# Sharing the late one-hot building between the Vector and Scalar engines in the PEER gate-spreading loop

A Trainium2 kernel in raw Bass, reviewed for correctness before it was run.

## The reference

~~~python
import math
import jax
import jax.numpy as jnp
from jax import lax
import numpy as np
D_MODEL = 1024
BATCH = 1
SEQ = 512
DEPTH = 1
ATTN_HEADS = 8
HEAD_DIM = 64
ATTN_WIDTH = ATTN_HEADS * HEAD_DIM
MOBA_BLOCK = 256
MOBA_TOPK = 3
MOBA_QCHUNK = 128
REL_BUCKETS = 32
REL_MAX_DISTANCE = 2048
GMLP_WIDTH = D_MODEL // 2
GMLP_GROUPS = 8
GMLP_GROUP_DIM = GMLP_WIDTH // GMLP_GROUPS
GMLP_CHUNK = 128
PEER_HEADS = 8
PEER_NKEYS = 128
PEER_EXPERTS = PEER_NKEYS * PEER_NKEYS
PEER_QDIM = 128
PEER_HALF = PEER_QDIM // 2
PEER_TOPK = 16
PEER_TOKCHUNK = 128
IN_WIDTH = 3 * ATTN_WIDTH + 2 * GMLP_WIDTH + 2 * D_MODEL
NORM_EPS = 1e-6
NEG_INF = -1e30
kernel_name = "hybrid_moba_gmlp_peer_block"
def rms_norm(x, g):
    xf = x.astype(jnp.float32)
    y = xf * lax.rsqrt(jnp.mean(xf * xf, axis=-1, keepdims=True) + NORM_EPS)
    return (y * g.astype(jnp.float32)).astype(x.dtype)
def layer_norm(x, g, b):
    xf = x.astype(jnp.float32)
    mu = jnp.mean(xf, axis=-1, keepdims=True)
    xc = xf - mu
    var = jnp.mean(xc * xc, axis=-1, keepdims=True)
    y = xc * lax.rsqrt(var + NORM_EPS) * g.astype(jnp.float32) + b.astype(jnp.float32)
    return y.astype(x.dtype)
def t5_bucket(rel):
    max_exact = REL_BUCKETS // 2
    n = jnp.maximum(rel, 0)
    nf = jnp.maximum(n, max_exact).astype(jnp.float32)
    large = max_exact + (jnp.log(nf / max_exact) / math.log(REL_MAX_DISTANCE / max_exact)
                         * (REL_BUCKETS - max_exact)).astype(jnp.int32)
    large = jnp.minimum(large, REL_BUCKETS - 1)
    return jnp.where(n < max_exact, n, large)
def moba_attention(q, k, v, rel_bias):
    B, S, H, dh = q.shape
    nb = -(-S // MOBA_BLOCK)
    pad = nb * MOBA_BLOCK - S
    q = q.transpose(0, 2, 1, 3)
    k = jnp.pad(k.transpose(0, 2, 1, 3), ((0, 0), (0, 0), (0, pad), (0, 0)))
    v = jnp.pad(v.transpose(0, 2, 1, 3), ((0, 0), (0, 0), (0, pad), (0, 0)))
    kb = k.reshape(B, H, nb, MOBA_BLOCK, dh)
    vb = v.reshape(B, H, nb, MOBA_BLOCK, dh)
    scale = dh ** -0.5
    q_blk = jnp.arange(S) // MOBA_BLOCK
    n_slots = min(MOBA_TOPK, nb - 1)
    if n_slots > 0:
        k_mean = jnp.mean(kb.astype(jnp.float32), axis=3)
        score = jnp.einsum('bhsd,bhnd->bhsn', q.astype(jnp.float32), k_mean)
        fully_past = jnp.arange(nb)[None, :] < q_blk[:, None]
        score = jnp.where(fully_past, score, NEG_INF)
        _, sel = lax.top_k(score, n_slots)
    else:
        sel = jnp.zeros((B, H, S, 0), jnp.int32)
    sel_valid = jnp.arange(n_slots)[None, :] < q_blk[:, None]
    nc = S // MOBA_QCHUNK
    q_c = q.reshape(B, H, nc, MOBA_QCHUNK, dh).transpose(2, 0, 1, 3, 4)
    sel_c = sel.reshape(B, H, nc, MOBA_QCHUNK, n_slots).transpose(2, 0, 1, 3, 4)
    valid_c = sel_valid.reshape(nc, MOBA_QCHUNK, n_slots)
    rb = rel_bias.T.astype(jnp.float32)
    b_ix = jnp.arange(B)[:, None, None]
    h_ix = jnp.arange(H)[None, :, None]
    offs = jnp.arange(MOBA_BLOCK)
    def one_chunk(args):
        qc, selc, validc, ci = args
        q_pos = ci * MOBA_QCHUNK + jnp.arange(MOBA_QCHUNK)
        own = (ci * MOBA_QCHUNK) // MOBA_BLOCK
        k_own = lax.dynamic_index_in_dim(kb, own, axis=2, keepdims=False)
        v_own = lax.dynamic_index_in_dim(vb, own, axis=2, keepdims=False)
        rel = q_pos[:, None] - (own * MOBA_BLOCK + offs)[None, :]
        lg = (jnp.einsum('bhqd,bhkd->bhqk', qc, k_own).astype(jnp.float32) * scale
              + rb[:, t5_bucket(rel)])
        logits = [jnp.where(rel >= 0, lg, NEG_INF)]
        for j in range(n_slots):
            idx = selc[..., j]
            k_j = kb[b_ix, h_ix, idx]
            rel_j = q_pos[:, None] - (idx[..., None] * MOBA_BLOCK + offs)
            lg = (jnp.einsum('bhqd,bhqkd->bhqk', qc, k_j).astype(jnp.float32) * scale
                  + rb[h_ix[..., None], t5_bucket(rel_j)])
            logits.append(jnp.where(validc[:, j][:, None], lg, NEG_INF))
        p = jax.nn.softmax(jnp.concatenate(logits, axis=-1), axis=-1).astype(vb.dtype)
        out = jnp.einsum('bhqk,bhkd->bhqd', p[..., :MOBA_BLOCK], v_own)
        for j in range(n_slots):
            v_j = vb[b_ix, h_ix, selc[..., j]]
            out = out + jnp.einsum('bhqk,bhqkd->bhqd',
                                   p[..., (j + 1) * MOBA_BLOCK:(j + 2) * MOBA_BLOCK], v_j)
        return out
    out = lax.map(one_chunk, (q_c, sel_c, valid_c, jnp.arange(nc)))
    return out.transpose(1, 0, 3, 2, 4).reshape(B, S, H * dh)
def spatial_gating(z_u, z_v, ln_g, ln_b, w_s, b_s):
    B, S, _ = z_u.shape
    u = jax.nn.gelu(z_u)
    v = layer_norm(jax.nn.gelu(z_v), ln_g, ln_b)
    nch = S // GMLP_CHUNK
    vc = v.reshape(B, nch, GMLP_CHUNK, GMLP_GROUPS, GMLP_GROUP_DIM)
    causal = jnp.tril(jnp.ones((GMLP_CHUNK, GMLP_CHUNK), dtype=bool))
    w = jnp.where(causal, w_s, jnp.zeros((), w_s.dtype)).astype(v.dtype)
    mixed = jnp.einsum('gts,bnsgc->bntgc', w, vc) + b_s.T[:, :, None].astype(v.dtype)
    return u * mixed.reshape(B, S, GMLP_WIDTH)
def token_mixing(h, w_in, gmlp_ln_g, gmlp_ln_b, gmlp_w_s, gmlp_b_s, rel_bias,
                 w_branch_attn, w_branch_gmlp, w_out):
    B, S, _ = h.shape
    proj = h @ w_in
    a3 = 3 * ATTN_WIDTH
    cuts = [ATTN_WIDTH, 2 * ATTN_WIDTH, a3, a3 + GMLP_WIDTH, a3 + 2 * GMLP_WIDTH,
            a3 + 2 * GMLP_WIDTH + D_MODEL]
    q, k, v, z_u, z_v, g_attn, g_gmlp = jnp.split(proj, cuts, axis=-1)
    heads = (B, S, ATTN_HEADS, HEAD_DIM)
    y_attn = moba_attention(q.reshape(heads), k.reshape(heads), v.reshape(heads), rel_bias)
    y_gmlp = spatial_gating(z_u, z_v, gmlp_ln_g, gmlp_ln_b, gmlp_w_s, gmlp_b_s)
    merged = (jax.nn.sigmoid(g_attn) * (y_attn @ w_branch_attn)
              + jax.nn.sigmoid(g_gmlp) * (y_gmlp @ w_branch_gmlp))
    return merged @ w_out
def peer_ffn(h, w_query, sub_keys, expert_u, expert_v):
    B, S, D = h.shape
    T = B * S
    x = h.reshape(T, D)
    q = (x @ w_query).reshape(T, PEER_HEADS, 2, PEER_HALF).astype(jnp.float32)
    sk = sub_keys.astype(jnp.float32)
    s1 = jnp.einsum('thd,kd->thk', q[:, :, 0], sk[0])
    s2 = jnp.einsum('thd,kd->thk', q[:, :, 1], sk[1])
    v1, i1 = lax.top_k(s1, PEER_TOPK)
    v2, i2 = lax.top_k(s2, PEER_TOPK)
    cand = (v1[..., :, None] + v2[..., None, :]).reshape(T, PEER_HEADS, PEER_TOPK * PEER_TOPK)
    sc, flat = lax.top_k(cand, PEER_TOPK)
    e = (jnp.take_along_axis(i1, flat // PEER_TOPK, axis=-1) * PEER_NKEYS
         + jnp.take_along_axis(i2, flat % PEER_TOPK, axis=-1))
    g = jax.nn.softmax(sc, axis=-1).astype(h.dtype)
    nchunk = T // PEER_TOKCHUNK
    def one_chunk(args):
        xc, ec, gc = args
        u = expert_u[ec]
        a = jax.nn.gelu(jnp.einsum('cd,chkd->chk', xc, u))
        return jnp.einsum('chk,chkd->cd', gc * a, expert_v[ec])
    out = lax.map(one_chunk, (x.reshape(nchunk, PEER_TOKCHUNK, D),
                              e.reshape(nchunk, PEER_TOKCHUNK, PEER_HEADS, PEER_TOPK),
                              g.reshape(nchunk, PEER_TOKCHUNK, PEER_HEADS, PEER_TOPK)))
    return out.reshape(B, S, D)
def setup_inputs(seed: int = 0) -> dict:
    key = jax.random.key(seed)
    ks = jax.random.split(key, 24)
    f32 = jnp.float32
    L = DEPTH
    def nrm(k, shape, scale):
        return jax.random.normal(k, shape, f32) * scale
    return {
        "x": nrm(ks[0], (BATCH, SEQ, D_MODEL), 1.0),
        "c": nrm(ks[1], (BATCH, D_MODEL), 1.0),
        "ada_w": nrm(ks[2], (L, D_MODEL, 6 * D_MODEL), 0.5 * D_MODEL ** -0.5),
        "ada_b": nrm(ks[3], (L, 6 * D_MODEL), 0.02),
        "pre_g1": 1.0 + nrm(ks[4], (L, D_MODEL), 0.02),
        "post_g1": 1.0 + nrm(ks[5], (L, D_MODEL), 0.02),
        "w_in": nrm(ks[6], (L, D_MODEL, IN_WIDTH), D_MODEL ** -0.5),
        "gmlp_ln_g": 1.0 + nrm(ks[7], (L, GMLP_WIDTH), 0.02),
        "gmlp_ln_b": nrm(ks[8], (L, GMLP_WIDTH), 0.02),
        "gmlp_w_s": nrm(ks[9], (L, GMLP_GROUPS, GMLP_CHUNK, GMLP_CHUNK), GMLP_CHUNK ** -0.5),
        "gmlp_b_s": 1.0 + nrm(ks[10], (L, GMLP_GROUPS, GMLP_CHUNK), 0.02),
        "rel_bias": nrm(ks[11], (REL_BUCKETS, ATTN_HEADS), 0.5),
        "w_branch_attn": nrm(ks[12], (L, ATTN_WIDTH, D_MODEL), ATTN_WIDTH ** -0.5),
        "w_branch_gmlp": nrm(ks[13], (L, GMLP_WIDTH, D_MODEL), GMLP_WIDTH ** -0.5),
        "w_out": nrm(ks[14], (L, D_MODEL, D_MODEL), D_MODEL ** -0.5),
        "pre_g2": 1.0 + nrm(ks[15], (L, D_MODEL), 0.02),
        "post_g2": 1.0 + nrm(ks[16], (L, D_MODEL), 0.02),
        "peer_w_query": nrm(ks[17], (L, D_MODEL, PEER_HEADS * PEER_QDIM), D_MODEL ** -0.5),
        "peer_sub_keys": nrm(ks[18], (L, 2, PEER_NKEYS, PEER_HALF), PEER_HALF ** -0.5),
        "peer_u": nrm(ks[19], (L, PEER_EXPERTS, D_MODEL), D_MODEL ** -0.5),
        "peer_v": nrm(ks[20], (L, PEER_EXPERTS, D_MODEL), D_MODEL ** -0.5),
    }
def reference(x, c, ada_w, ada_b, pre_g1, post_g1, w_in, gmlp_ln_g, gmlp_ln_b,
              gmlp_w_s, gmlp_b_s, rel_bias, w_branch_attn, w_branch_gmlp, w_out,
              pre_g2, post_g2, peer_w_query, peer_sub_keys, peer_u, peer_v):
    cond = jax.nn.silu(c)
    for l in range(DEPTH):
        mod = cond @ ada_w[l] + ada_b[l]
        sh1, sc1, gt1, sh2, sc2, gt2 = jnp.split(mod[:, None, :], 6, axis=-1)
        h = rms_norm(x, pre_g1[l]) * (1.0 + sc1) + sh1
        y = token_mixing(h, w_in[l], gmlp_ln_g[l], gmlp_ln_b[l], gmlp_w_s[l], gmlp_b_s[l],
                         rel_bias, w_branch_attn[l], w_branch_gmlp[l], w_out[l])
        x = x + gt1 * rms_norm(y, post_g1[l])
        h = rms_norm(x, pre_g2[l]) * (1.0 + sc2) + sh2
        y = peer_ffn(h, peer_w_query[l], peer_sub_keys[l], peer_u[l], peer_v[l])
        x = x + gt2 * rms_norm(y, post_g2[l])
    return x
_drawn_inputs = setup_inputs
def setup_inputs(seed=0):
    import zlib
    import numpy as np
    out = dict(_drawn_inputs(seed))
    spreads = {}
    factors = {'gmlp_ln_g': 3.466, 'gmlp_ln_b': 3.648, 'gmlp_b_s': 2.87, 'post_g2': 8.0}
    for name, (base, spread) in spreads.items():
        noise = np.random.default_rng([zlib.crc32(name.encode()), seed]).standard_normal(out[name].shape)
        drawn = base * np.exp(spread * noise) if base else spread * noise
        out[name] = jnp.asarray(drawn.astype(out[name].dtype))
    for name, factor in factors.items():
        out[name] = (out[name] * factor).astype(out[name].dtype)
    return out
~~~

## The kernel before

This version passed the check below.

Parts that the change does not touch are left out, as marked.

~~~python
from contextlib import ExitStack
import math
import numpy as np
import concourse.bass as bass
from concourse import mybir
P = 128
D = 1024
S = 512
NT = S // P
KD = D // P
HALF = 512
H, DH = 8, 64
AW = H * DH
GW = D // 2
G, GD = 8, 64
BUCKETS, MAX_DIST = 32, 2048
PH, NK, QD = 8, 128, 128
TOPK = 16
EPS = 1e-6
NEG = -1e30
LOWEST = -3.0e38
F32 = mybir.dt.float32
F32R = mybir.dt.float32r
U32 = mybir.dt.uint32
ALU = mybir.AluOpType
ACT = mybir.ActivationFunctionType
AX = mybir.AxisListType.X
N_ADA, N_IN = 6 * D // HALF, (3 * AW + 2 * GW + 2 * D) // HALF
ADA_FIRST = 4
BLOCKS = [("in", b) for b in range(N_IN)] + [(kind, b) for kind in ("branch", "out") for b in range(2)]
BLOCK_NO = {block: n + ADA_FIRST - 1 for n, block in enumerate(BLOCKS)}
BLOCK_NO |= {("ada", b): b for b in range(ADA_FIRST - 1)}
RING = 3
GRP, XGRP = 4, 2
EXTRA = (1, 3)
PART = 3
ROWS = GRP + XGRP
DT = NT - 1
EX = P // 2
DS = DT * P - EX
STEP = 4
N_STEP = NK // STEP
CORNER = 4
CANDS = CORNER * TOPK + (TOPK - CORNER) * CORNER
EARLY = 32
OWN, SPLIT = NT - 1, NT - 2
POOL_ROWS = 2
SLICES = [(0, 8), (8, 64), (64, NK)]
def bucket_onehot():
    n = (S - 1) - np.arange(2 * S)
    exact = BUCKETS // 2
    nf = np.maximum(n, exact).astype(np.float32)
    large = exact + (np.log(nf / np.float32(exact)) / np.float32(math.log(MAX_DIST / exact))
                     * np.float32(BUCKETS - exact)).astype(np.int32)
    b = np.where(n < exact, n, np.minimum(large, BUCKETS - 1))
    hot = (np.arange(BUCKETS)[:, None] == b[None, :]) & (n >= 0)[None, :]
    return np.concatenate([hot, (n < 0)[None, :]]).astype(np.float32)
GATE_BLK = 5
def gate_jobs(a, b):
    return [("in", GATE_BLK + n // 4, n % 4) for n in range(a, b)]
def in_and_ada(n):
    jobs = [("in", n // 2, 2 * (n % 2) + i) for i in range(2)]
    if ADA_FIRST + n < N_ADA:
        jobs += [("ada", ADA_FIRST + n)]
    if n == 1:
        jobs += [("bt", h) for h in range(H)]
    return jobs
def gates_before(h):
    at = 4 + 2 * h if h < 4 else 8 + h
    return gate_jobs(at, at + 1)
def gates_behind(h):
    return gate_jobs(5 + 2 * h, 6 + 2 * h) if h < 4 else []
JOBS = {}
for _names in (
# ... lines 75 to 93 left out
BESIDE = [job for t in range(2, NT) for job in [("pq", t, f) for f in range(2)] + [("sc", t, q) for q in range(4)]] \
    + [("kT", t) for t in range(1, DT)]
PLACES, _used = {}, [0] * 8
for _job in list(JOBS) + BESIDE:
    JOBS.setdefault(_job, len(JOBS))
    _bank = JOBS[_job] % 8 if _job not in BESIDE else BESIDE.index(_job) % 6
    PLACES[_job] = (_bank, _used[_bank])
    _used[_bank] += 1
NORMS = [(0, t) for t in range(NT)] + [(1, 0), (1, 1), (2, 0), (2, 1), (1, 2), (1, 3), (2, 2), (2, 3)]
NORM_NO = {norm: n + 1 for n, norm in enumerate(NORMS)}
def build(nc, x, c, ada_w, ada_b, rows_g, w_in, ln_gb, w_s, b_s, rel, w_branch, w_out, w_query, keys,
  u_exp, u_by_key, v_exp, hot, ident_in, anti_in, out):
    bias_dram = nc.dram_tensor("bias_scratch", [H, 2 * S], F32, kind="Internal").ap()
    ctx = ExitStack()
    with ctx:
        def sb(name, shape, dt=F32):
            return ctx.enter_context(nc.sbuf_tensor(name, shape, dt))
        def sem(name):
            return ctx.enter_context(nc.semaphore(name))
        base_byte = -(-nc.sbuf_base // 64) * 64
        def at(name, kb, shape, dt=F32):
            t = nc.alloc_sbuf_tensor_at(name, shape, dt, offset=base_byte + int(kb * 1024))
            return t[tuple(slice(None) for _ in shape)]
# ... lines 117 to 149 left out
        pqT = at("pqT", 24, [P, PH, P])
        acc0 = at("acc0", 28, [P, D])
        skb = at("skb", 32, [P, 2 * NK])
        junk2 = at("junk2", 87.5, [P, D])
        picks = [at(f"picks{t}", kb, [P, 3, P]) for t, kb in enumerate((99.5, 101, 177, 175.5))]
        h2T = at("h2T", 119.5, [P, KD, S])
        wq = at("wq", 135.5, [P, 2, KD, HALF])
# ... lines 157 to 162 left out
        starts = at("starts", 102.5, [P, P])
        expd = [at(f"expd{e}", kb, [P, P]) for e, kb in enumerate((91.5, 103, 108.5, 109))]
        h2 = [at(f"h2_{t}", kb, [P, D]) for t, kb in enumerate((183.5, 187.5, 183.5))] + [h2_own]
        scores = at("scores", 191.5, [P, 2, PH, 2 * NK])
        early, late = (at(f"lists{e}", kb, [P, 1280]) for e, kb in enumerate((92, 103.5)))
        def places_of(t):
            m = early if t == 0 else late
            return (m[:, 0:384].bitcast(U32).rearrange("p (n h k) -> p n h k", n=3, h=PH),
                    m[:, 384:768].rearrange("p (n h k) -> p n (h k)", n=3, h=PH),
                    m[:, 768:1024].rearrange("p (a s) -> p a s", a=2),
                    m[:, 1024:1280].rearrange("p (n k) -> p n k", n=2 * PH))
        iota_f = small[:, 224:240]
        esum, einv = small[:, 240:248], small[:, 248:256]
        split_at = 183.5
        h2_hi = at("h2_hi", split_at, [P, KD, DS], F32R)
        h2_lo = at("h2_lo", split_at + 10, [P, KD, DS], F32R)
        picksT = at("picksT", 178.5, [P, 3, DS])
        h2x = at("h2x", 203.5, [P, D])
        idx_by = at("idx_by", 182.25, [P, NK // GRP, ROWS], U32)
        ex_picks = at("ex_picks", 183, [P, 2, EX])
        gate_by = at("gate_by", 175.5, [P, NK // GRP, ROWS])
        first_hot1 = [at(f"first_hot1_{r}", kb, [P, 4, P]) for r, kb in enumerate((109.5, 111.5))]
        first_hot2 = [at(f"first_hot2_{r}", kb, [P, 4, P]) for r, kb in enumerate((113.5, 115.5))]
        apart = at("apart", 117.5, [P, 4, P])
        hot1 = [at(f"hot1_{r}", kb, [P, 4, P]) for r, kb in enumerate((163.5, 165.5, 167.5, 169.5))]
        hot2 = [at(f"hot2_{r}", kb, [P, 4, P]) for r, kb in enumerate((24, 26, 171.5, 32))]
        lane_i = at("lane_i", 174.5, [P, P], mybir.dt.int32)
        lane = at("lane", 175, [P, P])
        staged = [at("staged0", 35.5, [P, NK, P]), at("staged1", 99.5, [P, NK, P]), at("staged2", 67.5, [P, NK, EX])]
        u_raw = at("u_raw", 99.5, [P, STEP, KD, P])
        v_raw = at("v_raw", 115.5, [P, STEP, D])
        w_row = at("w_row", 131.5, [P, STEP, DS])
        u_hi = at("u_hi", 137.5, [P, 2, KD, P], F32R)
        u_lo = at("u_lo", 145.5, [P, 2, KD, P], F32R)
        v_hi = at("v_hi", 153.5, [P, 2, D], F32R)
        v_lo = at("v_lo", 161.5, [P, 2, D], F32R)
        gel = at("gel", 169.5, [P, 2, DS])
        gated = at("gated", 172.5, [P, 2, DS])
        g_both = at("g_both", 177, [P, 2, DS, 2], F32R)
        u_rows = at("u_rows", 35.5, [P, ROWS, D])
        v_rows = at("v_rows", 59.5, [P, ROWS, D])
        acc_x = at("acc_x", 24, [P, D])
        fold = at("fold", 83.5, [P, 2, EX])
        y_out = at("y_out", 99.5, [P, DT, D])
        y_parts = at("y_parts", 111.5, [P, D])
# ... lines 208 to 212 left out
        def y_bank(t, f):
            return (banks[2 * t + f] if t < DT - 1 else banks[6 + f])[:, :]
        def mod(row):
            return gate2[:, :] if row == 5 else mods5[:, row, :]
        def cols(a, n=1):
            return small[:, a:a + n]
        sumsq, ms, rstd = (lambda k, t: cols(4 * k + t)), (lambda k, t: cols(16 + 4 * k + t)), \
            (lambda k, t: cols(32 + 4 * k + t))
        mhalf = cols(48)
        one = cols(49)
        four_picks = small[:, 216:224].rearrange("p (a j) -> p a j", a=2)
        bs = cols(52, G)
# ... lines 225 to 234 left out
        banks = [ctx.enter_context(nc.psum_tensor(f"bank{i}", [P, HALF], F32)) for i in range(8)]
# ... lines 236 to 292 left out
        w_dram = nc.dram_tensor("w_scratch", [P, NK, DS], F32, kind="Internal").ap()
        DS_GROUPS = P // 4
        ALL_GROUPS = DS // 4
# ... lines 296 to 324 left out
        def _(sp):
# ... lines 326 to 380 left out
            def load_gates(q, b):
                sp.dma_start(w_row[:, q], w_rows[b]).then_inc(w_row_in[q], 16)
            def store_gates(t, lo, hi, signal):
                sp.wait_ge(w_staged, min(DS_GROUPS * (t + 1), ALL_GROUPS))
                n = min(P, DS - t * P)
                sp.dma_start(w_dram[:, lo:hi, t * P:t * P + n], staged[t][:, lo:hi, 0:n]).then_inc(signal, 16)
            sp.wait_ge(scores_read, NT)
            for half in range(2):
# ... lines 389 to 421 left out
            sp.wait_ge(out_ready, 1)
            sp.dma_start(out[0, OWN * P:(OWN + 1) * P, :], acc0).then_inc(out_stored, 16)
            for t in range(DT):
                for f in range(2):
# ... lines 426 to 430 left out
        def _(pool):
            chain = [0]
            def link(ins):
                chain[0] += 1
                ins.then_inc(pool_chain, 1)
# ... lines 436 to 462 left out
            for k, t in NORMS[NT:2 * NT]:
                norm(k, t)
            pool.memset(one, 1.0).then_inc(pool_const, 1)
            link(pool.iota(lane_i, pattern=[[1, P]], base=0, channel_multiplier=0))
            pool.tensor_copy(lane, lane_i).then_inc(pool_const, 1)
            for k, t in NORMS[2 * NT:3 * NT]:
                norm(k, t)
# ... lines 470 to 481 left out
            def gather_v(n, part):
                gather(n, part, v_exp, v_rows, idx_v, idx_v_set, v_rows_in)
            def gate_rows(n, g, to, token, some):
                slots = 2 if len(some) == 4 else 4
                if not isinstance(g, int) or g >= 2:
                    pool.wait_ge(w_full, g - (slots - 1))
                    pool.nop().then_inc(pool_passed, 1)
                if not isinstance(n, int) or n:
                    pool.wait_ge(hot2_pool, n)
                    pool.nop().then_inc(pool_passed, 1)
                four = slice(token, token + 4) if isinstance(token, int) else bass.ds(token, 4)
                pool.tensor_copy(four_picks, picksT[:, 1:3, four]).then_inc(picks_copied, 1)
                pool.wait_ge(picks_copied, n + 1)
                pool.nop().then_inc(pool_passed, 1)
# ... lines 496 to 539 left out
        def _(pe):
# ... lines 541 to 661 left out
            def match_keys(t):
                stored(pe, ("pq", t, 0), ("pq", t, 1))
                for q in range(4):
                    o = start("sc", t, q)
                    for e in range(2):
                        last = pe.matmul(o[:, e * 256:(e + 1) * 256], pqT[:, 2 * q + e, :], skb,
                                         start=True, stop=True)
                    full(last, "sc", t, q)
            def picks_across(t):
# ... lines 671 to 681 left out
            h2_across(3)
            stored(pe, *[j for j in JOBS if j not in BESIDE and JOBS[j] >= JOBS["h2T", 3, 1] - 7])
            def spread(g, place, ones, gates):
                if isinstance(g, int):
                    if g >= 2:
                        pe.wait_ge(w_staged, g - 1)
                else:
                    pe.wait_ge(w_staged, g - 1)
                for j in range(4):
                    last = pe.matmul(banks[6 + place % 2][:, j * P:(j + 1) * P], ones[:, j], gates[:, j],
                                     start=True, stop=True)
                last.then_inc(w_full, 1)
            for g in range(EARLY):
                pe.wait_ge(hot1_act, g + 1)
                pe.wait_ge(hot2_pool, g + 1)
                spread(g, g, first_hot1[g % 2], first_hot2[g % 2])
                t, n = 2 + g // (PH + 1), g % (PH + 1)
                if t < NT:
                    if n < PH:
                        query(t, n)
                    else:
                        match_keys(t)
            pe.wait_ge(w_staged, EARLY)
            picks_across(1)
            picks_across(2)
            stored(pe, ("kT", 1), ("kT", 2))
            with pe.Fori(EARLY // 4, ALL_GROUPS // 4) as m:
                for q in range(4):
                    pe.wait_ge(hots_dve, m * 4 + (q - (EARLY - 1)))
                    if q % 2 == 1:
                        pe.wait_ge(hot2_pool, m * 2 + (EARLY // 2 + q // 2 + 1))
                    spread(m * 4 + q, q, hot1[q], hot2[q])
            def first(j, r):
                pe.wait_ge(u_lo_done, j + 1)
                if not isinstance(j, int) or j >= 2:
                    pe.wait_ge(gel_done, j - 1)
                o = banks[6 + r][:, 0:DS]
                for k in range(KD):
                    pe.matmul(o, u_hi[:, r, k], h2_hi[:, k], start=(k == 0), stop=False)
                    pe.matmul(o, u_hi[:, r, k], h2_lo[:, k], start=False, stop=False)
                    last = pe.matmul(o, u_lo[:, r, k], h2_hi[:, k], start=False, stop=(k == KD - 1))
                last.then_inc(a_full, 1)
            def second(j, r):
                pe.wait_ge(v_lo_done, j + 1)
                pe.wait_ge(g_lo_done, j + 1)
                is_first, is_last = (isinstance(j, int) and j == n for n in (0, NK - 1))
                both = g_both[:, r, DS - EX:DS].rearrange("p t a -> p (t a)")
                for f in range(2):
                    o, half = banks[2 * (DT - 1) + f][:, :], slice(f * HALF, (f + 1) * HALF)
                    pe.matmul(o, both, v_hi[:, r, half], start=is_first, stop=False)
                    last = pe.matmul(o, both, v_lo[:, r, half], start=False, stop=is_last)
                if is_last:
                    last.then_inc(y_full, 1)
                for t in range(DT - 1):
                    hi, lo = (g_both[:, r, t * P:(t + 1) * P, a] for a in range(2))
                    for f in range(2):
                        o, half = banks[2 * t + f][:, :], slice(f * HALF, (f + 1) * HALF)
                        pe.matmul(o, hi, v_hi[:, r, half], start=is_first, stop=False)
                        pe.matmul(o, hi, v_lo[:, r, half], start=False, stop=False)
                        last = pe.matmul(o, lo, v_hi[:, r, half], start=False, stop=is_last)
                    if is_last:
                        last.then_inc(y_full, 1)
                if not is_last:
                    last.then_inc(v_done, 1)
            pe.wait_ge(w_staged, ALL_GROUPS)
            pe.wait_ge(h2_lo_done, 1)
            first(0, 0)
            for q in range(STEP):
                first(q + 1, (q + 1) % 2)
                second(q, q % 2)
            with pe.Fori(1, N_STEP - 1) as n:
                for q in range(STEP):
                    first(n * STEP + (q + 1), (q + 1) % 2)
# ... lines 755 to 762 left out
            for f in range(2):
                half = slice(f * HALF, (f + 1) * HALF)
                pe.matmul(banks[6 + f][EX:P, :], fold[:, 1], acc_x[:, half], start=True, stop=True)
                pe.wait_ge(parts_copied, f + 1)
                pe.matmul(banks[6 + f][0:EX, :], fold[:, 0], y_parts[:, half], start=True, stop=True).then_inc(folded, 1)
        @block.scalar
        def _(act):
# ... lines 770 to 777 left out
            act.wait_ge(c_in, 16)
            act.activation(ecol, ccol, ACT.Exp, scale=-1.0).then_inc(cond_exp, 1)
            for f in range(2):
                o = take(act, "ext", f)
# ... lines 782 to 790 left out
            for b in range(GATE_BLK):
                if b == 1:
                    for h in range(H):
                        o = take(act, "bt", h)
                        act.activation(bias[:, h, :], o[:, :], ACT.Copy).then_inc(free("bt", h), 1)
                if b == 2:
                    continue
                for j in range(4):
                    o = take(act, "in", b, j)
                    done = free("in", b, j)
                    if b == 0:
                        act.activation(qT[:, j, :], o[:, :], ACT.Copy, scale=DH ** -0.5).then_inc(done, 1)
                    elif b == 1:
                        act.activation(kT[:, j, :], o[:, :], ACT.Copy).then_inc(done, 1)
# ... lines 805 to 840 left out
            for t in range(NT):
                for f in range(2):
                    if (t, f) == (0, 0):
                        multiplied(act, ("pv", H - 1))
                    o = take(act, "mT", t, f)
                    act.activation(quads(mT, t, f), four(o), ACT.Copy, scale=0.5).then_inc(free("mT", t, f), 1)
            def mixer_out(t):
                for f in range(2):
# ... lines 849 to 875 left out
            def query(t, f):
                if t and f == 0:
                    multiplied(act, *[("sc", t - 1, q) for q in range(4)])
                o = take(act, "pq", t, f)
                act.activation(pqT[:, 4 * f:4 * f + 4, :], four(o), ACT.Copy).then_inc(free("pq", t, f), 1)
            def match_keys(t):
                if t >= 2:
                    act.wait_ge(scores_read, t - 1)
                else:
                    act.wait_ge(merge_read, 1)
                for q in range(4):
# ... lines 887 to 889 left out
            def picks_across(t):
                o = take(act, "kT", t)
                n = min(P, DS - t * P)
                act.activation(picksT[:, :, t * P:t * P + n],
                               o[:, 0:3 * P].rearrange("p (a t) -> p a t", a=3)[:, :, 0:n], ACT.Copy)\
                    .then_inc(free("kT", t), 1)
            for t in range(2):
                h2_across(t)
                query(t, 0)
                query(t, 1)
                match_keys(t)
                mixer_out(t + 2)
                squares_of(1, t + 2, nat[:, t + 2, :], junk2)
            x_squares(2)
            gates_exp(0)
            x_squares(3)
            picks_across(0)
            h2_across(2)
            h2_across(3)
            def stage(g, r, t, at_token):
                act.wait_ge(w_full, g + 1)
                o = banks[6 + r][:, :].rearrange("p (t b) -> p b t", t=4)
                tokens = slice(at_token, at_token + 4) if isinstance(at_token, int) else bass.ds(at_token, 4)
                act.activation(staged[t][:, :, tokens], o, ACT.Copy).then_inc(w_staged, 1)
            def stages(t, lo, hi):
                with act.Fori(lo, hi) as m:
                    for r in range(2):
                        stage(m * 2 + (t * DS_GROUPS + r), r, t, m * 8 + 4 * r)
            def first_hots(g):
                r = g % 2
                if g >= 2:
                    act.wait_ge(w_full, g - 1)
                if g >= 1:
                    act.wait_ge(hot1_act, g)
                for j in range(4):
                    at_t = slice(4 * g + j, 4 * g + j + 1)
                    ins = act.activation(apart[:, j], lane, ACT.Abs, bias=picksT[:, 0, at_t], scale=-1.0)
                ins.then_inc(apart_done, 1)
                act.wait_ge(apart_done, g + 1)
                act.activation(first_hot1[r], apart, ACT.Relu, bias=one, scale=-1.0).then_inc(hot1_act, 1)
            act.wait_ge(h2_ready, NT)
            act.wait_ge(sq_ready, sq[0])
            multiplied(act, *group("y"))
            act.wait_ge(pool_const, 2)
            stored(act, ("kT", 0))
            first_hots(0)
            first_hots(1)
            for g in range(EARLY):
                stage(g, g % 2, 0, 4 * g)
                if g + 2 < EARLY:
                    first_hots(g + 2)
                t, n = 2 + g // (PH + 1), g % (PH + 1)
                if t < NT and n in (3, 7):
                    query(t, n // 4)
                elif t < NT and n == PH:
                    match_keys(t)
                if g == 14:
                    gates_exp(1)
                if g == 26:
                    gates_exp(2)
            act.wait_ge(h2x_in, 32)
            act.activation(h2_hi, h2T[:, :, 0:DS], ACT.Copy).then_inc(h2_hi_done, 1)
            gates_exp(3)
            picks_across(1)
            picks_across(2)
            act.wait_ge(picks_ready, NT)
            act.wait_ge(h2_lo_done, 1)
            act.wait_ge(ex_in, 64)
            multiplied(act, ("kT", 1), *group("pq"))
            stages(1, 0, DS_GROUPS // 2)
            act.wait_ge(w_stored[0], 16)
            stages(2, 0, (ALL_GROUPS - 2 * DS_GROUPS) // 2)
            def u_high(j, q):
                r = q % 2
                act.wait_ge(u_raw_in[q], 16 * turn(j, q))
                if not isinstance(j, int) or j >= 2:
                    act.wait_ge(a_full, j - 1)
                act.activation(u_hi[:, r], u_raw[:, q], ACT.Copy).then_inc(u_hi_done, 1)
            def v_high(j, q):
                r = q % 2
                act.wait_ge(v_raw_in[q], 16 * turn(j, q))
                if not isinstance(j, int) or j >= 2:
                    act.wait_ge(v_done, j - 1)
                act.activation(v_hi[:, r], v_raw[:, q], ACT.Copy).then_inc(v_hi_done, 1)
            def block_step(b, q):
                r = q % 2
                act.wait_ge(a_full, b + 1)
                if not isinstance(b, int) or b >= 2:
                    act.wait_ge(gated_done, b - 1)
                act.activation(gel[:, r], banks[6 + r][:, 0:DS], ACT.Gelu_apprx_tanh).then_inc(gel_done, 1)
                if not isinstance(b, int) or b + 2 < NK:
                    u_high(b + 2, (q + 2) % STEP)
                act.wait_ge(gated_done, b + 1)
                if not isinstance(b, int) or b >= 2:
                    act.wait_ge(v_done, b - 1)
                act.activation(g_both[:, r, :, 0], gated[:, r], ACT.Copy).then_inc(g_hi_done, 1)
                if not isinstance(b, int) or b + 1 < NK:
                    v_high(b + 1, (q + 1) % STEP)
            def own_gelu(n):
# ... lines 989 to 993 left out
            for q in range(STEP):
                block_step(q, q)
                if q == 1:
                    own_gelu(0)
            with act.Fori(1, N_STEP - 1) as n:
                for q in range(STEP):
                    block_step(n * STEP + q, q)
# ... lines 1001 to 1007 left out
            act.wait_ge(sq_ready, sq[0])
            act.activation(junk3, acc0, ACT.Square, accum_out=y_sq[:, 2 * DT:2 * DT + 1]).then_inc(y_squared, 1)
            act.wait_ge(y_full, 1)
            for f in range(2):
# ... lines 1012 to 1023 left out
        def _(dve):
            chain = [0]
            def link(ins):
                chain[0] += 1
                ins.then_inc(dve_chain, 1)
# ... lines 1029 to 1033 left out
            for k in range(KD):
                dve.tensor_copy(cond[:, k, :], scol[:, k:k + 1].to_broadcast([P, P])).then_inc(cond_ready, 1)
            dve.wait_ge(ada_b_in, 16)
            def plus_bias(b):
                o = take(dve, "ada", b)
                half = mod(b // 2)[:, (b % 2) * HALF:(b % 2 + 1) * HALF]
                dve.tensor_tensor(half, o[:, :], half, ALU.add).then_inc(free("ada", b), 1)
            def with_gain(row, gain, one, by=ALU.add):
                link(dve.scalar_tensor_tensor(mod(row), mod(row), one, gain, by, ALU.mult))
            for b in range(ADA_FIRST):
# ... lines 1044 to 1152 left out
            def pick(t):
# ... lines 1154 to 1223 left out
                for a in range(2):
                    for half in range(2):
                        heads = slice(4 * half, 4 * half + 4)
                        rows = slice(4 * TOPK * half, 4 * TOPK * half + 4 * TOPK)
                        wide = [P, 4 * TOPK, TOPK]
                        tick(dve.tensor_tensor(match, iota_f.unsqueeze(1).to_broadcast(wide),
                                               pair[:, a, rows].unsqueeze(2).to_broadcast(wide), ALU.is_equal))
                        settled()
                        four = match.rearrange("p (h s) j -> p h s j", h=4)
                        tick(dve.tensor_tensor(four, four,
                                               top_f.rearrange("p (h a) j -> p h a j", a=2)[:, heads, a]
                                               .unsqueeze(2).to_broadcast([P, 4, TOPK, TOPK]), ALU.mult))
                        settled()
                        tick(dve.tensor_reduce(picks[t][:, a, rows], match, AX, ALU.add))
                        settled()
            def divide(t):
# ... lines 1240 to 1245 left out
                dve.tensor_tensor(picks[t][:, 2, :].rearrange("p (h k) -> p h k", h=PH), heads,
                                  einv.unsqueeze(2).to_broadcast([P, PH, TOPK]), ALU.mult).then_inc(picks_ready, 1)
            x_step(0)
            x_step(1)
# ... lines 1250 to 1252 left out
            dve.wait_ge(h2_ready, 2)
            tick(dve.tensor_copy(iota_f, iota_i))
            pick(0)
            x_step(2)
            x_step(3)
            divide(0)
            multiplied(dve, ("h2T", 0, 0), ("h2T", 0, 1))
            h2_step(2)
            h2_step(3)
            pick(1)
            pick(2)
            divide(1)
            pick(3)
            divide(2)
            tick(dve.scalar_tensor_tensor(starts.bitcast(U32), picks[SPLIT][:, 0, :], float(NK), picks[SPLIT][:, 1, :],
                                          ALU.mult, ALU.add))
            settled()
            dve.nop().then_inc(ex_ready, 1)
            dve.wait_ge(h2_hi_done, 1)
            dve.tensor_tensor(h2_lo, h2T[:, :, 0:DS], h2_hi.bitcast(F32), ALU.subtract).then_inc(h2_lo_done, 1)
            divide(3)
            link(dve.memset(acc0, 0.0))
            dve.wait_ge(picks_ready, NT)
            by_four = [picks[OWN][:, a].rearrange("p (n s) -> p n s", s=GRP) for a in range(3)]
            mine = (slice(0, 3, 2), slice(0, 2)), (slice(4, 6), slice(2, 4))
            for to, of in mine:
                ins = dve.scalar_tensor_tensor(idx_by[:, :, to], by_four[0][:, :, of], float(NK), by_four[1][:, :, of],
                                               ALU.mult, ALU.add)
            tick(ins)
            settled()
            for to, of in mine:
                ins = dve.tensor_copy(gate_by[:, :, to], by_four[2][:, :, of])
            ins.then_inc(ex_placed, 1)
            dve.wait_ge(ex_in, 64)
            by_two = [ex_picks[:, a].rearrange("p (n s) -> p n s", s=XGRP) for a in range(2)]
            dve.tensor_copy(gate_by[:, :, 1:4:2], by_two[1]).then_inc(ex_placed, 1)
            dve.tensor_copy(idx_by[:, :, 1:4:2], by_two[0].bitcast(U32)).then_inc(idx_ready, 1)
            stored(dve, ("kT", 1), ("kT", 2))
            dve.wait_ge(pool_const, 2)
            with dve.Fori(EARLY // 4, ALL_GROUPS // 4) as m:
                for r in range(4):
                    dve.wait_ge(w_full, m * 4 + (r - 3))
                    dve.tensor_tensor(hot1[r], lane.unsqueeze(1).to_broadcast([P, 4, P]),
                                      picksT[:, 0, bass.ds(m * 16 + 4 * r, 4)].unsqueeze(2).to_broadcast([P, 4, P]),
                                      ALU.is_equal)
                    for j in range(4 if r % 2 == 0 else 4 - POOL_ROWS):
                        token = bass.ds(m * 16 + (4 * r + j), 1)
                        ins = dve.tensor_scalar(hot2[r][:, j], lane, picksT[:, 1, token], picksT[:, 2, token],
                                                ALU.is_equal, ALU.mult)
                    ins.then_inc(hots_dve, 1)
            def u_low(j, q):
                r = q % 2
                dve.wait_ge(u_hi_done, j + 1)
                dve.tensor_tensor(u_lo[:, r], u_raw[:, q], u_hi[:, r].bitcast(F32), ALU.subtract)\
                    .then_inc(u_lo_done, 1)
            def v_low(j, q):
                r = q % 2
                dve.wait_ge(v_hi_done, j + 1)
                dve.tensor_tensor(v_lo[:, r], v_raw[:, q], v_hi[:, r].bitcast(F32), ALU.subtract)\
                    .then_inc(v_lo_done, 1)
            def block_step(b, q):
                r = q % 2
                dve.wait_ge(gel_done, b + 1)
                dve.wait_ge(w_row_in[q], 16 * turn(b, q))
                dve.tensor_tensor(gated[:, r], gel[:, r], w_row[:, q], ALU.mult).then_inc(gated_done, 1)
                if not isinstance(b, int) or b + 2 < NK:
                    u_low(b + 2, (q + 2) % STEP)
                dve.wait_ge(g_hi_done, b + 1)
                dve.tensor_tensor(g_both[:, r, :, 1], gated[:, r], g_both[:, r, :, 0].bitcast(F32), ALU.subtract)\
                    .then_inc(g_lo_done, 1)
            def next_values(b, q):
                if not isinstance(b, int) or b + 1 < NK:
                    v_low(b + 1, (q + 1) % STEP)
            def own(n, q):
# ... lines 1327 to 1329 left out
                if q < 2:
                    dve.wait_ge(u_rows_in[part], n * rows_in + rows_in)
                    for s in slots:
                        ins = dve.scalar_tensor_tensor(u_rows[:, s], u_rows[:, s], 1.0, h2x if s in EXTRA else h2_own,
                                                       ALU.mult, ALU.mult, accum_out=dots[:, s:s + 1])
                    ins.then_inc(u_rows_used[part], 1)
                    return
                after_first = not isinstance(n, int) or n > 0
                if q == 2:
                    dve.wait_ge(own_gelu_done, n + 1)
                    if after_first:
                        dve.wait_ge(v_rows_used[1], n)
                    at_n = slice(n, n + 1) if isinstance(n, int) else bass.ds(n, 1)
                    dve.tensor_tensor(coef, dots_gelu, gate_by[:, at_n].rearrange("p o s -> p (o s)"), ALU.mult)\
                        .then_inc(coef_tick, 1)
                    dve.wait_ge(coef_tick, n + 1)
                dve.wait_ge(v_rows_in[part], n * rows_in + rows_in)
                for s in slots:
                    into = acc_x if s in EXTRA else acc0
                    if s == 1 and after_first:
                        dve.wait_ge(acc_tick, n * 4 - 1)
                    elif s == 1:
                        dve.wait_ge(ex_placed, 3)
                    elif s == 2:
                        dve.wait_ge(acc_tick, n * 4 + 1)
                    elif s == 3:
                        dve.wait_ge(acc_tick, n * 4 + 2)
                    elif s == 4:
                        dve.wait_ge(v_rows_used[0], n + 1)
                    elif s == 5:
                        dve.wait_ge(acc_tick, n * 4 + 4)
                    ins = dve.scalar_tensor_tensor(into, v_rows[:, s], coef[:, s:s + 1], into, ALU.mult, ALU.add)
                    ins.then_inc(v_rows_used[part] if s % PART == PART - 1 else acc_tick, 1)
            u_low(0, 0)
            u_low(1, 1)
            v_low(0, 0)
            dve.wait_ge(h2x_in, 32)
            dve.wait_ge(ex_placed, 2)
            dve.wait_ge(w_full, ALL_GROUPS)
            dve.memset(acc_x, 0.0).then_inc(ex_placed, 1)
            for q in range(STEP):
                block_step(q, q)
                own(0, q)
                next_values(q, q)
            dve.wait_ge(w_slice[len(SLICES) - 1], 16)
            two = ident.rearrange("p (t a) -> p t a", a=2)
            dve.tensor_tensor(fold[:, 0], two[:, :, 0], two[:, :, 1], ALU.add)
            dve.tensor_tensor(fold[:, 1], ident[:, 0:EX], ident[:, EX:P], ALU.add).then_inc(fold_ready, 1)
            with dve.Fori(1, N_STEP - 1) as n:
                for q in range(STEP):
                    block_step(n * STEP + q, q)
                    own(n, q)
                    next_values(n * STEP + q, q)
            for q in range(STEP):
                block_step(NK - STEP + q, q)
                own(N_STEP - 1, q)
                next_values(NK - STEP + q, q)
            dve.wait_ge(v_rows_used[1], N_STEP)
            dve.wait_ge(y_normed, 1)
            r = y_rstd[:, DT:DT + 1]
            link(dve.scalar_tensor_tensor(acc0, acc0, r, gate2, ALU.mult, ALU.mult))
            dve.tensor_tensor(acc0, xr[:, OWN, :], acc0, ALU.add).then_inc(out_ready, 1)
            for t in range(DT):
                r = y_rstd[:, t:t + 1]
                dve.wait_ge(y_normed, t + 2)
                for f in range(2):
                    half = slice(f * HALF, (f + 1) * HALF)
                    link(dve.scalar_tensor_tensor(y_out[:, t, half], y_bank(t, f), r, gate2[:, half],
                                                  ALU.mult, ALU.mult))
                    dve.tensor_tensor(y_out[:, t, half], xr[:, t, half], y_out[:, t, half], ALU.add)\
                        .then_inc(out_ready, 1)
def kernel(x, c, ada_w, ada_b, pre_g1, post_g1, w_in, gmlp_ln_g, gmlp_ln_b, gmlp_w_s, gmlp_b_s, rel_bias,
           w_branch_attn, w_branch_gmlp, w_out, pre_g2, post_g2, peer_w_query, peer_sub_keys, peer_u, peer_v):
    import concourse.bacc as bacc
    from concourse.bass_utils import run_bass_kernel_spmd
    a = np.asarray
# ... lines 1406 to 1423 left out
    args = [nc.dram_tensor(k, list(v.shape), F32, kind="ExternalInput").ap() for k, v in arrays.items()]
    out = nc.dram_tensor("out", [1, S, D], F32, kind="ExternalOutput").ap()
# ... lines 1426 to 1428 left out
~~~

## The change

In the late gate-spreading loop (groups 32 to 79) the Vector engine builds four `hot1` and most `hot2` one-hot tiles per trip, and its load limits the loop. The change hands one of the four `hot1` places (`ACT_PLACE = 2`) to the Scalar engine, which already builds the early one-hots as `Relu(1 - |pick - lane|)`. The Scalar engine builds that tile one trip ahead, between its copies out of PSUM, through a scratch tile `late_apart` laid over `acc0`. The zeroing of `acc0` therefore moves behind the end of the loop.

~~~diff
--- before.py
+++ after.py
@@ -44,8 +44,9 @@
 CANDS = CORNER * TOPK + (TOPK - CORNER) * CORNER
 EARLY = 32
 OWN, SPLIT = NT - 1, NT - 2
 POOL_ROWS = 2
+ACT_PLACE = 2
 SLICES = [(0, 8), (8, 64), (64, NK)]
 def bucket_onehot():
     n = (S - 1) - np.arange(2 * S)
     exact = BUCKETS // 2
@@ -182,9 +183,9 @@
         ex_picks = at("ex_picks", 183, [P, 2, EX])
         gate_by = at("gate_by", 175.5, [P, NK // GRP, ROWS])
         first_hot1 = [at(f"first_hot1_{r}", kb, [P, 4, P]) for r, kb in enumerate((109.5, 111.5))]
         first_hot2 = [at(f"first_hot2_{r}", kb, [P, 4, P]) for r, kb in enumerate((113.5, 115.5))]
-        apart = at("apart", 117.5, [P, 4, P])
+        apart, late_apart = (at(f"apart{n}", kb, [P, 4, P]) for n, kb in enumerate((117.5, 28)))
         hot1 = [at(f"hot1_{r}", kb, [P, 4, P]) for r, kb in enumerate((163.5, 165.5, 167.5, 169.5))]
         hot2 = [at(f"hot2_{r}", kb, [P, 4, P]) for r, kb in enumerate((24, 26, 171.5, 32))]
         lane_i = at("lane_i", 174.5, [P, P], mybir.dt.int32)
         lane = at("lane", 175, [P, P])
@@ -707,8 +708,10 @@
             stored(pe, ("kT", 1), ("kT", 2))
             with pe.Fori(EARLY // 4, ALL_GROUPS // 4) as m:
                 for q in range(4):
                     pe.wait_ge(hots_dve, m * 4 + (q - (EARLY - 1)))
+                    if q == ACT_PLACE:
+                        pe.wait_ge(hot1_act, m + (EARLY + 1 - EARLY // 4))
                     if q % 2 == 1:
                         pe.wait_ge(hot2_pool, m * 2 + (EARLY // 2 + q // 2 + 1))
                     spread(m * 4 + q, q, hot1[q], hot2[q])
             def first(j, r):
@@ -910,12 +913,23 @@
                 act.wait_ge(w_full, g + 1)
                 o = banks[6 + r][:, :].rearrange("p (t b) -> p b t", t=4)
                 tokens = slice(at_token, at_token + 4) if isinstance(at_token, int) else bass.ds(at_token, 4)
                 act.activation(staged[t][:, :, tokens], o, ACT.Copy).then_inc(w_staged, 1)
-            def stages(t, lo, hi):
-                with act.Fori(lo, hi) as m:
-                    for r in range(2):
-                        stage(m * 2 + (t * DS_GROUPS + r), r, t, m * 8 + 4 * r)
+            def late_hots(m):
+                act.wait_ge(w_full, m * 4 + (ACT_PLACE - 3))
+                act.wait_ge(hot1_act, m + (EARLY - EARLY // 4))
+                for j in range(4):
+                    token = m * 16 + (4 * ACT_PLACE + j)
+                    at_t = slice(token, token + 1) if isinstance(m, int) else bass.ds(token, 1)
+                    ins = act.activation(late_apart[:, j], lane, ACT.Abs, bias=picksT[:, 0, at_t], scale=-1.0)
+                ins.then_inc(apart_done, 1)
+                act.wait_ge(apart_done, m + (EARLY + 1 - EARLY // 4))
+                act.activation(hot1[ACT_PLACE], late_apart, ACT.Relu, bias=one, scale=-1.0).then_inc(hot1_act, 1)
+            def four_stages(t, m, more):
+                for r in range(4):
+                    stage(m * 4 + r, r % 2, t, m * 16 + (4 * r - t * P))
+                    if r == ACT_PLACE and more:
+                        late_hots(m + 1)
             def first_hots(g):
                 r = g % 2
                 if g >= 2:
                     act.wait_ge(w_full, g - 1)
@@ -955,11 +969,15 @@
             act.wait_ge(picks_ready, NT)
             act.wait_ge(h2_lo_done, 1)
             act.wait_ge(ex_in, 64)
             multiplied(act, ("kT", 1), *group("pq"))
-            stages(1, 0, DS_GROUPS // 2)
+            late_hots(EARLY // 4)
+            with act.Fori(EARLY // 4, 2 * DS_GROUPS // 4) as m:
+                four_stages(1, m, True)
             act.wait_ge(w_stored[0], 16)
-            stages(2, 0, (ALL_GROUPS - 2 * DS_GROUPS) // 2)
+            with act.Fori(2 * DS_GROUPS // 4, ALL_GROUPS // 4 - 1) as m:
+                four_stages(2, m, True)
+            four_stages(2, ALL_GROUPS // 4 - 1, False)
             def u_high(j, q):
                 r = q % 2
                 act.wait_ge(u_raw_in[q], 16 * turn(j, q))
                 if not isinstance(j, int) or j >= 2:
@@ -1270,9 +1288,8 @@
             dve.nop().then_inc(ex_ready, 1)
             dve.wait_ge(h2_hi_done, 1)
             dve.tensor_tensor(h2_lo, h2T[:, :, 0:DS], h2_hi.bitcast(F32), ALU.subtract).then_inc(h2_lo_done, 1)
             divide(3)
-            link(dve.memset(acc0, 0.0))
             dve.wait_ge(picks_ready, NT)
             by_four = [picks[OWN][:, a].rearrange("p (n s) -> p n s", s=GRP) for a in range(3)]
             mine = (slice(0, 3, 2), slice(0, 2)), (slice(4, 6), slice(2, 4))
             for to, of in mine:
@@ -1291,11 +1308,12 @@
             dve.wait_ge(pool_const, 2)
             with dve.Fori(EARLY // 4, ALL_GROUPS // 4) as m:
                 for r in range(4):
                     dve.wait_ge(w_full, m * 4 + (r - 3))
-                    dve.tensor_tensor(hot1[r], lane.unsqueeze(1).to_broadcast([P, 4, P]),
-                                      picksT[:, 0, bass.ds(m * 16 + 4 * r, 4)].unsqueeze(2).to_broadcast([P, 4, P]),
-                                      ALU.is_equal)
+                    if r != ACT_PLACE:
+                        dve.tensor_tensor(hot1[r], lane.unsqueeze(1).to_broadcast([P, 4, P]),
+                                          picksT[:, 0, bass.ds(m * 16 + 4 * r, 4)].unsqueeze(2)
+                                          .to_broadcast([P, 4, P]), ALU.is_equal)
                     for j in range(4 if r % 2 == 0 else 4 - POOL_ROWS):
                         token = bass.ds(m * 16 + (4 * r + j), 1)
                         ins = dve.tensor_scalar(hot2[r][:, j], lane, picksT[:, 1, token], picksT[:, 2, token],
                                                 ALU.is_equal, ALU.mult)
@@ -1365,8 +1383,9 @@
             v_low(0, 0)
             dve.wait_ge(h2x_in, 32)
             dve.wait_ge(ex_placed, 2)
             dve.wait_ge(w_full, ALL_GROUPS)
+            link(dve.memset(acc0, 0.0))
             dve.memset(acc_x, 0.0).then_inc(ex_placed, 1)
             for q in range(STEP):
                 block_step(q, q)
                 own(0, q)
~~~

## The check

The check is the build for the chip, then a run in the instruction-level simulator with its race detector on. The run must end, and the outputs must be finite and agree with the reference within bounds. The ways it can end:

A. it passes
B. a data race: two accesses to the same memory (SBUF, PSUM or DRAM) that nothing orders, a PSUM bank conflict among them
C. a semaphore race: a wait that different increments can meet, or an increment or clear that is not ordered with a wait and can change what the wait sees
D. deadlock or hang: instructions wait on each other for ever, whether the build finds the cycle, the simulator stops, or the run times out
E. NaN or inf turns up in an output or on the way
F. wrong values: finite, but they differ from the reference by more than the check allows
G. a read of memory that was never written or still holds another tile's data, or an access out of bounds
H. the build refuses the kernel: no space, an operand or instruction that the hardware rules do not allow, or a check of the builder such as low-precision accumulation
I. the chip stops the program with an error

## The review, before the run

**Trip counts.** `DS = 320`, so `ALL_GROUPS = 80`, `DS_GROUPS = 32`, and the PE and DVE loops run m = 8..19. ACT calls `late_hots(8)`, then `late_hots(m + 1)` for m = 8..15 and 16..18, giving 8..19: twelve tiles for twelve trips. `four_stages` covers groups 32..63, 64..75 and 76..79. Its token offsets are 0..124 in `staged[1]` and 0..60 in `staged[2]`, which is 64 wide. The last pick read is token 19·16+11 = 315, below 320. Safe.

**`hot1_act` and `apart_done`.** Both stand at 32 after `first_hots`, and only ACT increments them. `late_hots(8)` waits for `hot1_act` 32 and `apart_done` 33, then raises `hot1_act` to 33. PE at m = 8 waits for m+25 = 33. Each later trip moves all of these by one. Safe.

**Deadlock.** `late_hots(m+1)` needs `w_full` 4m+3, which `stage(4m+2)` has just seen. PE's group 4m+6 needs that tile and `w_staged` 4m+5. ACT reaches both without waiting for group 4m+6. Of the groups, the `w_stored[0]` wait depends only on the first 32. Safe.

**`hot1[2]` reuse.** `w_full >= 4m-1` means group 4m-2, its last reader, is done. `v_lo[:, 1]` later covers 165.5–169.5 KB, but DVE writes it behind `v_hi_done`, after all of ACT's stages. Safe.

**`late_apart` (28–30 KB) over `acc0` (28–32 KB).** Its rewrite waits for the previous Relu through `hot1_act`. The moved memset follows `dve.wait_ge(w_full, ALL_GROUPS)`; group 78 waited for the last `hot1_act`, so ACT's use is over. `link` stays on the memset, and the first accumulation into `acc0` comes later. Earlier occupants: the old memset followed `divide(3)`, and ACT waits for `picks_ready` NT, which `divide(3)` raises. Safe.

**Numerics.** |pick − lane| followed by Relu(1 − ·) is exact for small integers and already used in the early part.

**Build.** A loop-register offset in an ACT `bias` operand is new in the code shown. DVE's `tensor_scalar` already takes such pointer scalars, so a refusal is only a small risk.

**`picksT`, the least trusted place.** ACT is now a late reader of this tile: `bias=picksT[:, 0, at_t]`. `late_hots(8)` reads tokens 136..139, which ACT's own `picks_across(1)` writes (columns 128..255). That write increments `free("kT", 1)`. PE and DVE both wait for it with `stored(..., ("kT", 1), ("kT", 2))`. ACT has no such wait before `late_hots(8)`.

What ACT waits for after that write does not cover it:
- `picks_ready` NT and `h2_lo_done` come from DVE work that depends on earlier ACT work (`h2_hi`, the exponentials), not on `picks_across`.
- `ex_in` appears to move `starts` and `picks[SPLIT]` behind `ex_ready`; its issue code is not shown.
- `multiplied(act, ("kT", 1), *group("pq"))` waits for PE's products, not for ACT's copy of them.
- `w_full >= 31` and `hot1_act >= 32` are met by groups and one-hots that precede the copy.

So the first trip holds a read after write on one engine with no semaphore between. From m = 9 on, `w_full >= 35` covers it, because PE passed its `stored` before group 32.

The Trainium skill's VectorE page says program order on one engine does not make a read after write safe, and names a ScalarE result used as the next op's scale. Here `picks_across(2)` stands between, so silicon may well return the right value.

The code shows how strictly it keeps this rule. `stored(act, ("kT", 0))` stands before `first_hots(0)` for exactly this tile and engine, although `h2_across(2)` and `h2_across(3)` lie between. `tick(ins)` and `settled()` stand between the `idx_by` and `gate_by` writes merely for an overlay. A detector that demands those waits should report this pair. The repair is `stored(act, ("kT", 1), ("kT", 2))` before `late_hots(EARLY // 4)`.

Chances: A 22%, B 66%, C 2%, D 2%, E 0.5%, F 1.5%, G 1%, H 4.5%, I 0.5%.

Forecast: B.

## The result

The version failed with a data race.

~~~text
RaceCondition: Single-core race (core 0)
READ(picksT_110) without proper synchronization with prior op WRITE(picksT_110) which is Activation instruction #386, but this READ is only synchronized with Activation instructions through #385.
Prior Instruction I-4115 : ACT Activation wait:S[bank_full0]>=28 out=[dt.float32@picksT_110_set+128:[[960, 128], [320, 3], [1, 128]]] in=[dt.float32@bank0_set:[[512, 128], [1, 384]], 0, 1, 0] func=ActivationFunctionType.Copy  update:S[bank_free0]++1
Current Instruction I-4127 : ACT Activation wait:S[hot1_act]>=32 out=[dt.float32@apart1_120_set:[[512, 128], [1, 128]]] in=[dt.float32@lane_130_set:[[128, 128], [1, 128]], dt.float32@picksT_110_set+136:[[960, 128], [1, 1]], -1, 0] func=ActivationFunctionType.Abs 
~~~

## The repair

A later version passed the same check. Against the failing version:

~~~diff
--- before.py
+++ after.py
@@ -964,18 +964,19 @@
             act.wait_ge(h2x_in, 32)
             act.activation(h2_hi, h2T[:, :, 0:DS], ACT.Copy).then_inc(h2_hi_done, 1)
             gates_exp(3)
             picks_across(1)
             picks_across(2)
             act.wait_ge(picks_ready, NT)
             act.wait_ge(h2_lo_done, 1)
             act.wait_ge(ex_in, 64)
             multiplied(act, ("kT", 1), *group("pq"))
+            stored(act, ("kT", 1), ("kT", 2))
             late_hots(EARLY // 4)
             with act.Fori(EARLY // 4, 2 * DS_GROUPS // 4) as m:
                 four_stages(1, m, True)
             act.wait_ge(w_stored[0], 16)
             with act.Fori(2 * DS_GROUPS // 4, ALL_GROUPS // 4 - 1) as m:
                 four_stages(2, m, True)
             four_stages(2, ALL_GROUPS // 4 - 1, False)
             def u_high(j, q):
                 r = q % 2
~~~

## Why

The fault lies in what stands between `picks_across(1)` and `late_hots(EARLY // 4)` on the Scalar engine. The change made ACT a late reader of `picksT` but gave it no wait for its own late write of that tile.

**The two instructions.** `picks_across(1)` copies a PSUM bank into `picksT[:, :, 128:256]` and increments `free("kT", 1)`. The tool shows this write as `picksT_110_set+128` with 128 columns in each of three rows, ending in `update:S[bank_free0]++1`. ("kT", 1) is entry 12 of `BESIDE`, and 12 % 6 is bank 0, so the names agree.

The read is `bias=picksT[:, 0, at_t]` in `late_hots`. At m = 8, place 2 and j = 0 the token is 8·16 + 8 = 136, the offset in `picksT_110_set+136`. The printed wait `S[hot1_act]>=32` is `m + (EARLY - EARLY // 4)` = 8 + 24. So the reported read is the first `Abs` of the call before the loop.

**Why no wait covers it.** Between write and read ACT waits for the ("kT", 2) product (`take` in `picks_across(2)`), `picks_ready`, `h2_lo_done`, `ex_in`, the full signals of `multiplied`, `w_full` and `hot1_act`.
- `multiplied` concerns PE's products, which ACT had already waited for before copying.
- `w_full >= 31` and `hot1_act >= 32` belong to the early groups, whose work ACT issued before the copy.
- `h2_lo_done` follows `h2_hi`, which ACT issued before `picks_across(1)`.
- `picks_ready` reaches NT through `divide(3)`.

None of these needs the copy to be complete. The tool says the read is synchronized through #385, one short of the write, #386. `gates_exp(3)` is called directly before `picks_across(1)`, and `divide(3)` presumably needs its result, which would explain 385. The bodies of both are partly left out, so this is an inference.

**Why the earlier version passed.** There ACT read no `picksT` after its late copies. DVE read those columns behind `stored(dve, ("kT", 1), ("kT", 2))`, and PE has the same wait before its loop. Moving one `hot1` tile from DVE to ACT moved a read away from the engine that held the wait.

**Later trips.** The call for m = 9 waits for `w_full` 35. PE can reach that only after its own `stored(pe, ("kT", 1), ("kT", 2))`, which stands before group 32. That orders every later read, including those of columns 256 and up that begin at m = 16. Only the call for m = 8 is exposed.

**The repair.** Its single added line is `stored(act, ("kT", 1), ("kT", 2))` before `late_hots(EARLY // 4)`. It makes ACT wait for the completion counts that its two copies raise. `stored` itself is left out; its use on PE and DVE, and the update printed on the write, point to the signal it waits on. This is a real ordering of write before read, not a way round the check. It cannot block, since both copies stand earlier in ACT's own stream.

The ("kT", 1) part cures the reported pair. By the trip count above, ("kT", 2) is not needed for that call; the line with ("kT", 1) alone was not run. The moved `acc0` memset, the `late_apart` overlay, the new PE wait on `hot1_act` and the register-held `bias` offset are unchanged by the repair and passed with it.

## On a chip

The evidence does not settle whether a chip would read a stale pick here. The Trainium skill's VectorE page says a same-engine read after write without a semaphore is unsafe, and that a ScalarE accumulator output used as the next op's scale was read stale, but also that one intervening op cured the measured DVE case; here `picks_across(2)` and several waits stand between. If the read were stale, `hot1` would be wrong for tokens among 136 to 139, and nothing in the code shown would report it.

## The review in hindsight

The forecast was right and named the pair that the tool reported: `late_hots(8)` reading tokens 136..139 after `picks_across(1)`. The deciding step was to treat ACT as a new reader of `picksT`, list the waits between the write and the read, and ask of each whether it implies that the copy had finished. The list left out the `take` in `picks_across(2)`, which by the tool's message does not cover the copy either. Noting that PE and DVE both hold `stored(..., ("kT", 1), ("kT", 2))` while ACT does not, and that `stored(act, ("kT", 0))` guards the early case, closed the argument. The repair it proposed is the line that later passed.

One supporting example fits less well. The `tick(ins)` and `settled()` before the `gate_by` writes guard a write after a read: `gate_by` at 175.5 KB overlays `picks[OWN]`, which the `idx_by` instructions read. It shows that the code waits on its own engine, but it is not the read-after-write rule that the paragraph was arguing.

## What to carry to other kernels

When work moves from one engine to another, list every tile the moved instructions read or write and check that the new engine has the ordering that the old engine's waits gave. An engine that wrote the tile itself is no exception: program order did not satisfy the race detector here, even with another instruction and several waits in between. Check the first trip apart from the steady state, because later trips may be covered by a signal from another engine that the first trip's threshold does not yet reach.
